# A change to a kernel

A Trainium2 kernel in raw Bass. Each change is traced through the code before it is run; then its result is given, and at the end why.

## The inputs

From the reference program:

~~~python
D_MODEL = 1024
BATCH = 1
SEQ = 256
DEPTH = 1
DEC_BATCH = 1
DEC_SEQ = 32
PAST_LEN = 256
CHUNK = 64
EPS = 1e-6
D_POOL = D_MODEL // 2
POOL_WINDOWS = (2, 4, 8, 16)
POOL_GROUPS = len(POOL_WINDOWS)
POOL_GW = D_POOL // POOL_GROUPS
POOL_OUT_GW = D_MODEL // POOL_GROUPS
POOL_PAD = max(POOL_WINDOWS) - 1
D_CONV = D_MODEL // 2
CONV_WIDTH = 31
CONV_PAD = CONV_WIDTH - 1
N_EXPERTS = 32
TOP_K = 4
D_FF = D_MODEL
SWIGLU_LIMIT = 7.0
SWIGLU_ALPHA = 1.702
D_IN = D_POOL + 2 * D_CONV
kernel_name = "hybrid_pool_conformer_moe_stream_step"
_drawn_inputs = setup_inputs
def setup_inputs(seed: int = 0) -> dict:
    key = jax.random.key(seed)
    ks = jax.random.split(key, 32)
    f32 = jnp.float32
    def nrm(k, shape, scale):
        return jax.random.normal(k, shape, f32) * scale
    D = D_MODEL
    return {
        "x_prompt": nrm(ks[0], (BATCH, SEQ, D), 1.0),
        "x_sample": nrm(ks[1], (DEC_BATCH, DEC_SEQ, D), 1.0),
        "state_pool": nrm(ks[2], (DEPTH, DEC_BATCH, POOL_PAD, D_POOL), 1.0),
        "state_conv": nrm(ks[3], (DEPTH, DEC_BATCH, CONV_PAD, D_CONV), 1.0),
        "c_prompt": nrm(ks[4], (BATCH, D), 1.0),
        "c_sample": nrm(ks[5], (DEC_BATCH, D), 1.0),
        "norm1_g": 1.0 + nrm(ks[6], (DEPTH, D), 0.02),
        "norm2_g": 1.0 + nrm(ks[7], (DEPTH, D), 0.02),
        "final_g": 1.0 + nrm(ks[8], (D,), 0.02),
        "w_ada": nrm(ks[9], (DEPTH, D, 6 * D), 0.3 * D ** -0.5),
        "b_ada": nrm(ks[10], (DEPTH, 6 * D), 0.02),
        "w_in": nrm(ks[11], (DEPTH, D, D_IN), D ** -0.5),
        "pool_w": nrm(ks[12], (DEPTH, POOL_GROUPS, POOL_GW, POOL_OUT_GW), POOL_GW ** -0.5),
        "pool_scale": 1.0 + nrm(ks[13], (DEPTH, D), 0.02),
        "conv_dw": nrm(ks[14], (DEPTH, CONV_WIDTH, D_CONV), CONV_WIDTH ** -0.5),
        "conv_b": nrm(ks[15], (DEPTH, D_CONV), 0.02),
        "conv_ln_g": 1.0 + nrm(ks[16], (DEPTH, D_CONV), 0.02),
        "conv_ln_b": nrm(ks[17], (DEPTH, D_CONV), 0.02),
        "conv_w_out": nrm(ks[18], (DEPTH, D_CONV, D), D_CONV ** -0.5),
        "gate_w": nrm(ks[19], (DEPTH, D, 2 * D), D ** -0.5),
        "gate_b": nrm(ks[20], (DEPTH, 2 * D), 0.02),
        "w_out": nrm(ks[21], (DEPTH, D, D), D ** -0.5),
        "router_w": nrm(ks[22], (DEPTH, D, N_EXPERTS), D ** -0.5),
        "router_b": nrm(ks[23], (DEPTH, N_EXPERTS), 0.01),
        "exp_w_gate": nrm(ks[24], (DEPTH, N_EXPERTS, D, D_FF), D ** -0.5),
        "exp_b_gate": nrm(ks[25], (DEPTH, N_EXPERTS, D_FF), 0.01),
        "exp_w_up": nrm(ks[26], (DEPTH, N_EXPERTS, D, D_FF), D ** -0.5),
        "exp_b_up": nrm(ks[27], (DEPTH, N_EXPERTS, D_FF), 0.01),
        "exp_w_down": nrm(ks[28], (DEPTH, N_EXPERTS, D_FF, D), D_FF ** -0.5),
        "exp_b_down": nrm(ks[29], (DEPTH, N_EXPERTS, D), 0.01),
    }
def setup_inputs(seed=0):
    import zlib
    import numpy as np
    out = dict(_drawn_inputs(seed))
    spreads = {}
    factors = {'state_pool': 3.946,
     'norm2_g': 4.665,
     'final_g': 8.887,
     'pool_scale': 7.116,
     'conv_b': 8.0,
     'conv_ln_g': 8.0,
     'conv_ln_b': 8.0,
     'gate_b': 8.0,
     'router_b': 4.356,
     'exp_b_gate': 31.609,
     'exp_b_up': 32.96,
     'exp_b_down': 64.0}
    for name, (base, spread) in spreads.items():
        noise = np.random.default_rng([zlib.crc32(name.encode()), seed]).standard_normal(out[name].shape)
        drawn = base * np.exp(spread * noise) if base else spread * noise
        out[name] = __import__('jax').numpy.asarray(drawn.astype(out[name].dtype))
    for name, factor in factors.items():
        out[name] = (out[name] * factor).astype(out[name].dtype)
    return out
~~~

## The kernel

This version passes the check below. Parts that the changes do not touch are left out, as marked.

~~~python
from contextlib import ExitStack
import concourse.bass as bass
from concourse import mybir
F32 = mybir.dt.float32
I32 = mybir.dt.int32
ALU = mybir.AluOpType
ACT = mybir.ActivationFunctionType
AX = mybir.AxisListType.X
P = 128
D = 1024
KD = D // P
NP_TOK, NS_TOK = 256, 32
TOK = NP_TOK + NS_TOK
TT = 3
ROWS = [P, P, NS_TOK]
EPS = 1e-6
WINDOWS = (2, 4, 8, 16)
POOL_PAD = max(WINDOWS) - 1
WIDTH = 31
CONV_PAD = WIDTH - 1
DC = D // 2
CT = DC // P
E = 32
TOPK = 4
LIMIT = 7.0
FAR = 3.4028234e38
ALPHA = 1.702
SLOTS = 64
MAX_ITEMS_E = -(-TOK // SLOTS)
MAX_ITEMS = E + TOPK * TOK // SLOTS
N_TAB = MAX_ITEMS + 2
HALF = 512
PSEG = [(POOL_PAD, 0, NP_TOK), (2 * POOL_PAD + NP_TOK, NP_TOK, NS_TOK)]
CSEG = [(CONV_PAD, 0, NP_TOK), (2 * CONV_PAD + NP_TOK, NP_TOK, NS_TOK)]
PEXT = TOK + 2 * POOL_PAD
CEXT = TOK + 2 * CONV_PAD
CW = CEXT - CONV_PAD
RING = 12
SLOT = 2 * D
PIECES = 12
FRONT = ([("ada", 0, k) for k in range(KD)] + [("in", c, 0) for c in (4, 2, 5, 3, 0, 1)]
         + [piece for c in range(8) for piece in (("gate", c, 0), ("ada", 1 + c // 4, 2 * c % 8), ("ada", 1 + c // 4, 2 * c % 8 + 1))]
         + [("pool", 0, 0)] + [("conv", h, 0) for h in range(2)] + [("out", q, h) for q in range(2) for h in range(2)])
N_FRONT = len(FRONT)
F_END = -(-N_FRONT // RING) * RING
USES = [len([f for f in range(N_FRONT) if f % RING == s]) for s in range(RING)]
CONV_SPLIT = 18
STATES_AT, MEAN_AT, VAR_AT = (1, 2), 5, 7
WO_BANK = (5, 6, 4, 5)
ACC_BANK = (4, 7, 6, 5, 4, 7)
BC_BANK = (None, 4, 7)
C_N1, C_GB, C_PS, C_CB, C_LG, C_LB, N_COLS = 0, 8, 24, 32, 36, 40, 44
def build(nc, x_prompt, x_sample, state_pool, state_conv, c_prompt, c_sample, norm1_g, norm2_g, final_g,
          w_ada, b_ada, w_in, pool_w, pool_scale, conv_dw, conv_b, conv_ln_g, conv_ln_b, conv_w_out,
          gate_w, gate_b, w_out, router_w, router_b, exp_w_gate, exp_b_gate, exp_w_up, exp_b_up,
          exp_w_down, exp_b_down, y_prompt, y_sample, new_pool_p, new_conv_p, new_pool_s, new_conv_s):
    with ExitStack() as ctx:
        def sb(name, shape, dt=F32):
            return ctx.enter_context(nc.sbuf_tensor(name, shape, dt))
        def sem(name):
            return ctx.enter_context(nc.semaphore(name))
        ring = sb("ring", [P, RING, SLOT])
        x = sb("x", [P, TT, D])
        h2 = sb("h2", [P, TT, D])
        ident = sb("ident", [P, P])
        before = sb("before", [P, P])
        ones = sb("ones", [P, P])
        slot_no = sb("slot_no", [P, 2, SLOTS])
        pick = sb("pick", [P, 2, P])
        ada_sel = sb("ada_sel", [12, 12, 32])
        bada = sb("bada", [12, HALF])
        n2rows = sb("n2rows", [64, HALF])
        stage = sb("stage", [N_COLS, P])
        c_stage = sb("c_stage", [2 * KD, P])
        c_cols = sb("c_cols", [P, 2 * KD])
# ... lines 76 to 91 left out
        base = sb("base", [P, 2, E + 1])
# ... lines 93 to 99 left out
        def view(start, *shape):
            n = 1
            for s in shape:
                n *= s
            a = arena[:, start:start + n]
            if len(shape) == 2:
                a = a.rearrange("p (a b) -> p a b", b=shape[1])
            return a
# ... lines 108 to 114 left out
        rows = view(12276, 3, HALF)
# ... lines 116 to 122 left out
        g1b = view(0, 2, D)
        a2b = view(2304, 2, D)
        sh2b = view(4352, 2, D)
        g2b = view(9216, 2, D)
# ... lines 127 to 147 left out
        bank = [ctx.enter_context(nc.psum_tensor(f"bank{i}", [P, HALF], F32)) for i in range(8)]
# ... lines 149 to 158 left out
        n2_ld = sem("n2_ld")
# ... lines 160 to 164 left out
        const = sem("const")
# ... lines 166 to 180 left out
        ada_mm = sem("ada_mm")
        rows_ready = sem("rows_ready")
# ... lines 183 to 192 left out
        a2rows = sem("a2rows")
# ... lines 194 to 207 left out
        pm_mm = sem("pm_mm")
        pm_ev = sem("pm_ev")
        cm_mm = sem("cm_mm")
        cm_ev = sem("cm_ev")
        merged_ready = sem("merged_ready")
        h2_zero = sem("h2_zero")
        bc_mm = sem("bc_mm")
        bc_ev = sem("bc_ev")
        wo_mm = sem("wo_mm")
        wo_ev = sem("wo_ev")
        x2_ready = sem("x2_ready")
        ssq2 = sem("ssq2")
        sqrt_ready = sem("sqrt_ready")
        mean2 = sem("mean2")
# ... lines 222 to 259 left out
        scat_add = sem("scat_add")
        col_ready = sem("col_ready")
        ssq3 = sem("ssq3")
        sqrt3 = sem("sqrt3")
        y_ready = sem("y_ready")
        stored = sem("stored")
        wada_v = w_ada[0].rearrange("(k p) n -> k p n", p=P)
        win_v = w_in[0].rearrange("(k p) n -> p k n", p=P)
        gate_v = gate_w[0].rearrange("(k p) n -> p k n", p=P)
        poolw_v = pool_w[0].rearrange("g c o -> c g o")
        convw_v = conv_w_out[0].rearrange("(k p) n -> p k n", p=P)
        wout_v = w_out[0].rearrange("(k p) n -> p k n", p=P)
        wg_v = exp_w_gate[0].rearrange("e (k p) n -> e p k n", p=P)
# ... lines 273 to 287 left out
        def front_ready(eng, f):
            eng.wait_ge(slot_ld[f % RING], 16 * (f // RING + 1))
        first_of = {}
        for f, (kind, a, b) in enumerate(FRONT):
# ... lines 292 to 297 left out
        def turned(eng, t, half):
            eng.wait_ge(h2T_mm, 2 * t + 1 + half)
            if t < 2:
                src = bank[2 * t + half][:, :].rearrange("p (k n) -> p k n", n=P)
                dst = h2T[:, 4 * half:4 * half + 4, P * t:P * (t + 1)]
            else:
                src = bank[(7, 3)[half]][:, 0:4 * NS_TOK].rearrange("p (k n) -> p k n", n=NS_TOK)
                dst = h2T_s[:, 4 * half:4 * half + 4, :]
            if half == 0:
                nc.scalar.activation(dst, src, ACT.Copy).then_inc(h2T_ev[0], 1)
            else:
                nc.vector.tensor_copy(dst, src).then_inc(h2T_ev[1], 1)
        block = ctx.enter_context(nc.Block())
        @block.sync
        def _(sp):
            sp.dma_start(x[:, 0:2, :], x_prompt[0].rearrange("(t p) d -> p t d", p=P)).then_inc(x_ld, 16)
            sp.dma_start(x[0:NS_TOK, 2, :], x_sample[0]).then_inc(x_ld, 16)
            for f in range(N_FRONT):
                if f >= RING:
                    sp.wait_ge(piece_used, f - RING + 1)
                src, dst = front_piece(f)
                sp.dma_start(dst, src).then_inc(slot_ld[f % RING], 16)
            def expert(e, last_use):
                for i in range(PIECES):
                    sp.wait_ge(piece_used, last_use(i))
                    w = (wg_v, wu_v, wd_v)[i // 4]
                    sp.dma_start(ring[:, i, :].rearrange("p (k n) -> p k n", k=2),
                                 w[e][:, 2 * (i % 4):2 * (i % 4) + 2, :]).then_inc(slot_ld[i], 16)
            expert(0, lambda i: max(f for f in range(N_FRONT) if f % RING == i) + 1)
            sp.wait_ge(base_ready, 1)
            with sp.Fori(1, E) as e:
                at = sp.value_load(base_i[0:1, bass.ds(e, 1)], min_val=1, max_val=MAX_ITEMS)
                expert(e, lambda i: at * PIECES + (F_END - PIECES + i + 1))
            sp.dma_start(fgb, final_g.rearrange("(a d) -> a d", a=1).broadcast_to([P, D])).then_inc(fg_ld, 16)
            for t in range(TT):
                sp.wait_ge(y_ready, t + 1)
                dst = y_sample[0] if t == 2 else y_prompt[0, P * t:P * (t + 1), :]
                sp.dma_start(dst, ybuf[0:ROWS[t], t, :]).then_inc(stored, 16)
            sp.wait_ge(stored, 16 * (4 + TT))
        @block.gpsimd
        def _(pool):
            g = nc.gpsimd
            n = [0]
            def step(ins):
                n[0] += 1
                ins.then_inc(chain_p, 1)
                pool.wait_ge(chain_p, n[0])
            step(g.memset(ident[:, :], 0.0))
            g.affine_select(out=ident[:, :], in_=ident[:, :], compare_op=ALU.not_equal, fill=1.0, base=0,
                            pattern=[[-1, P]], channel_multiplier=1).then_inc(const, 1)
            g.memset(ones[:, :], 1.0).then_inc(const, 1)
            g.memset(cT[:, :, :], 0.0).then_inc(const, 1)
            step(g.memset(ada_sel[:, :, :], 0.0))
            g.affine_select(out=ada_sel[:, :, :], in_=ada_sel[:, :, :], compare_op=ALU.not_equal, fill=1.0,
                            base=0, pattern=[[-1, 12], [0, 32]], channel_multiplier=1).then_inc(const, 1)
            g.memset(up_ext[:, :, 0:POOL_PAD], 0.0).then_inc(const, 1)
            step(g.memset(before[:, :], 1.0))
            g.affine_select(out=before[:, :], in_=before[:, :], compare_op=ALU.is_gt, fill=0.0, base=0,
                            pattern=[[1, P]], channel_multiplier=-1).then_inc(const, 1)
            step(g.memset(pick[:, :, :], 0.0))
            for j in range(4):
                ins = g.affine_select(out=pick[:, :, :], in_=pick[:, :, :], compare_op=ALU.not_equal, fill=1.0,
                                      base=-32 * j, pattern=[[-1, 2], [0, P]], channel_multiplier=1)
                step(ins) if j < 3 else ins.then_inc(const, 1)
            step(g.iota(slot_i[:, :, :], pattern=[[0, 2], [1, SLOTS]], base=0, channel_multiplier=0))
            step(g.tensor_copy(slot_no[:, :, :], slot_i[:, :, :]))
            step(g.iota(part_i, pattern=[[0, SLOTS]], base=0, channel_multiplier=1))
            step(g.tensor_copy(part_no[:, :], part_i))
            for w in range(CT):
                step(g.tensor_scalar(invc[:, w, :], slot_no[:, 0, 0:16], 1.0, float(WINDOWS[w]), ALU.add, ALU.min))
            g.memset(dwc[:, :, :], 0.0).then_inc(const, 1)
            for w in range(CT):
                pool.wait_ge(pu_ready, w + 1)
# ... lines 371 to 405 left out
        def _(act):
            a = nc.scalar
            for at, src in ((0, c_prompt[0]), (KD, c_sample[0])):
                act.dma_start(c_stage[at:at + KD, :], src.rearrange("(k p) -> k p", p=P)).then_inc(c_ld, 16)
            small = [(C_N1, norm1_g[0], 8), (C_GB, gate_b[0], 16), (C_PS, pool_scale[0], 8), (C_CB, conv_b[0], 4),
                     (C_LG, conv_ln_g[0], 4), (C_LB, conv_ln_b[0], 4)]
            for at, src, k in small:
                act.dma_start(stage[at:at + k, :], src.rearrange("(k p) -> k p", p=P)).then_inc(cols_ld, 16)
            act.dma_start(bada[:, :], b_ada[0].rearrange("(k n) -> k n", n=HALF)).then_inc(ada_ld, 16)
            act.dma_start(dw_stage, conv_dw[0]).then_inc(dw_ld, 16)
            act.dma_start(pool_stage[0], state_pool[0, 0]).then_inc(st_ld, 16)
# ... lines 417 to 421 left out
            for j in range(2):
                for gg in range(2):
                    act.dma_start(n2rows[32 * j + gg:32 * j + gg + 1, :], n2[:, j, :]).then_inc(n2_ld, 16)
            act.dma_start(rw[:, :, :], router_w[0].rearrange("(k p) e -> p k e", p=P)).then_inc(router_ld, 16)
            act.dma_start(rb[:, :], router_b[0:1, :]).then_inc(router_ld, 16)
# ... lines 427 to 432 left out
            a.activation(stat[:, 4:7], stat[:, 8:11], ACT.Sqrt).then_inc(sqrt_ready, 1)
            act.wait_ge(ada_mm, 1)
            a.activation(rows[:, 0, :], bank[4][:, :], ACT.Copy).then_inc(rows_ready, 1)
            act.wait_ge(stT, 1)
            act.wait_ge(xn_ready, 3)
            act.wait_ge(xT, KD)
            a.activation(up_ext[:, :, NP_TOK + POOL_PAD:NP_TOK + 2 * POOL_PAD],
                         bank[6][:, 0:CT * 32].rearrange("p (c n) -> p c n", n=32)[:, :, 0:POOL_PAD],
                         ACT.Copy).then_inc(hist_ready, 1)
            a.activation(uc_ext[:, :, NP_TOK + CONV_PAD:NP_TOK + 2 * CONV_PAD],
                         bank[6][:, 128:128 + CT * 32].rearrange("p (c n) -> p c n", n=32)[:, :, 0:CONV_PAD],
                         ACT.Copy).then_inc(hist_ready, 1)
            for n in range(12):
                if n in (0, 1, 4, 5):
# ... lines 447 to 456 left out
            for n in range(2 * KD):
# ... lines 458 to 460 left out
                if n in STATES_AT:
                    for i in range(2 * (n - STATES_AT[0]), 2 * (n - STATES_AT[0]) + 2):
                        act.wait_ge(outT, i + 1)
                        a.activation(out_stage[i], bank[6 + i % 2][0:(POOL_PAD, CONV_PAD)[i // 2], :],
                                     ACT.Copy).then_inc(out_ev, 1)
                elif n == STATES_AT[1] + 1:
                    for i, dst in enumerate((new_pool_p, new_pool_s, new_conv_p, new_conv_s)):
                        act.wait_ge(out_ev, i + 1)
                        act.dma_start(dst[0, 0], out_stage[i]).then_inc(stored, 16)
                elif n == MEAN_AT:
                    act.wait_ge(mean_mm, 1)
                    act.wait_ge(u_ready, CT)
                    a.activation(ln_mean, bank[6][:, 0:CW], ACT.Copy, scale=1.0 / DC).then_inc(mean_ready, 1)
                    act.wait_ge(cen_ready, 1)
                    a.activation(tmp[:, :, :], yc[:, :, :], ACT.Square).then_inc(sq_ready, 1)
                elif n == VAR_AT:
                    act.wait_ge(chain_a, 1)
                    a.activation(ln_mean, ln_var, ACT.Sqrt).then_inc(std_ready, 1)
                elif n == VAR_AT + 1:
                    act.wait_ge(yn_ready, 1)
                    for c in range(CT):
                        a.activation(tmp[:, c, :], yc[:, c, :], ACT.Sigmoid, scale=cols[:, C_LG + c:C_LG + c + 1],
                                     bias=cols[:, C_LB + c:C_LB + c + 1]).then_inc(zsig_ready, 1)
            for b in (1, 2):
                act.wait_ge(ada_mm, b + 1)
                a.activation(rows[:, b, :], bank[4 + b - 1][:, :], ACT.Copy).then_inc(rows_ready, 1)
            def spread(b):
                for i in range(8):
                    j, gg = i % 4, i // 4
                    act.wait_ge(bc_mm, 8 * (b - 1) + i + 1)
                    if i == 0:
                        act.wait_ge(merged_ready, KD)
                    src = bank[j][:, :] if gg == 0 else bank[BC_BANK[b]][32 * j:32 * j + 32, :]
                    dst = ((g1b, sh2b) if b == 1 else (a2b, g2b))[j // 2]
                    a.activation(dst[0:(P, NS_TOK)[gg], gg, HALF * (j % 2):HALF * (j % 2 + 1)], src,
                                 ACT.Copy).then_inc(bc_ev, 1)
            spread(1)
            for t in range(TT):
                r = ROWS[t]
                for hh in range(2):
                    act.wait_ge(x2_ready, 2 * t + hh + 1)
                    a.activation(h2[0:r, t, HALF * hh:HALF * (hh + 1)], x[0:r, t, HALF * hh:HALF * (hh + 1)],
                                 ACT.Square, accum_out=stat[0:r, 12 + 3 * hh + t:13 + 3 * hh + t]).then_inc(ssq2, 1)
                act.wait_ge(mean2, 2 + t)
                a.activation(stat[:, 4 + t:5 + t], stat[:, 8 + t:9 + t], ACT.Sqrt).then_inc(sqrt_ready, 1)
                if t == 0:
                    spread(2)
                    act.wait_ge(stored, 64)
                turned(act, t, 0)
            act.dma_start(bd_rows, exp_b_down[0]).then_inc(bd_ld, 16)
            act.wait_ge(logit_mm, 1)
            for j, src in enumerate((exp_b_gate, exp_b_up)):
                act.dma_start(bias_table[:, j, :], src[0]).then_inc(bias_ld, 16)
            act.wait_ge(shifted, 1)
            a.activation(rt[:, 5, :, :], rt[:, 4, :, :], ACT.Exp).then_inc(exp_ready, 1)
            act.wait_ge(wT_mm, 1)
            a.activation(wT[0:E, :], bank[6][0:E, 0:TOK], ACT.Copy).then_inc(wT_ev, 1)
            act.wait_ge(xg_mm, 1)
            a.activation(xg, bank[0][:, :], ACT.Copy).then_inc(xg_ev, 1)
            for i in range(2 * TT):
                r = ROWS[i // 2]
                act.wait_ge(accb_mm, i + 1)
                a.activation(acc[0:r, i // 2, HALF * (i % 2):HALF * (i % 2 + 1)], bank[ACC_BANK[i]][0:r, :],
                             ACT.Copy).then_inc(acc_init, 1)
                if i == 1:
                    act.wait_ge(xgT_mm, 1)
                    a.activation(xgT, bank[1][:, :], ACT.Copy).then_inc(xgT_ev, 1)
            for free in (y_ev, ohwT_ev):
                act.sem_inc(free, 1)
            act.wait_ge(base_ready, 1)
            items = act.value_load(base_i[0:1, E:E + 1], min_val=E, max_val=MAX_ITEMS)
            with act.Fori(0, items) as n:
                act.wait_ge(gate_read, n + 2)
                a.activation(gsig, gmin, ACT.Sigmoid, scale=ALPHA).then_inc(gsig_ready, 1)
                act.wait_ge(xg_mm, n + 2)
                a.activation(xg, bank[0][:, :], ACT.Copy).then_inc(xg_ev, 1)
                act.wait_ge(xgT_mm, n + 2)
                a.activation(xgT, bank[1][:, :], ACT.Copy).then_inc(xgT_ev, 1)
                act.wait_ge(ohwT_mm, n + 2)
                a.activation(ohwT, bank[1][:, 0:TT * P], ACT.Copy).then_inc(ohwT_ev, 1)
                act.wait_ge(y_mm, n + 1)
                a.activation(ysb, bank[5][:, :], ACT.Copy).then_inc(y_ev, 1)
            for t in range(TT):
                r = ROWS[t]
# ... lines 545 to 550 left out
        def _(dve):
            v = nc.vector
            n = [0]
            def step(ins):
                n[0] += 1
                ins.then_inc(chain_v, 1)
                dve.wait_ge(chain_v, n[0])
            def rstd(sums, count):
                ins = v.tensor_scalar(stat[:, 8:11], sums, 1.0 / D, EPS, ALU.mult, ALU.add)
                ins.then_inc(mean2, 1)
                dve.wait_ge(sqrt_ready, count)
                step(v.reciprocal(stat[:, 4:7], stat[:, 4:7]))
            step(v.memset(stat[:, :], 0.0))
            v.memset(n2rows[:, :], 0.0).then_inc(zeroed, 1)
            dve.wait_ge(cT1, 1)
            v.tensor_copy(c_cols[:, :], bank[5][:, 0:2 * KD]).then_inc(c_cols_ready, 1)
            dve.wait_ge(csig_ready, 1)
            dve.wait_ge(c_cols_ready, 1)
            dve.wait_ge(const, 3)
            v.tensor_tensor(cT[:, :, 0:2], c_cols[:, :].rearrange("p (g k) -> p k g", g=2),
                            csig[:, :].rearrange("p (g k) -> p k g", g=2), ALU.mult).then_inc(cT_ready, 1)
            dve.wait_ge(ssq, TT)
            rstd(stat[:, 0:3], 1)
            for t in range(TT):
                r = ROWS[t]
                v.tensor_scalar(h2[0:r, t, :], x[0:r, t, :], stat[0:r, 4 + t:5 + t], None, ALU.mult).then_inc(xn_ready, 1)
            for k in range(KD):
                dve.wait_ge(xT, k + 1)
                v.tensor_copy(hT[:, k, :], bank[k % 4][:, 0:TOK]).then_inc(xT_ev, 1)
            dve.wait_ge(colT, 1)
            v.tensor_copy(cols[:, :], bank[5][:, 0:N_COLS]).then_inc(cols_ready, 1)
            dve.wait_ge(cols_ready, 1)
            v.memset(uc_ext[:, :, 0:CONV_PAD], 0.0).then_inc(hist0_ready, 1)
            dve.wait_ge(const, 8)
            v.reciprocal(invc[:, :, :], invc[:, :, :]).then_inc(mod_ready, 1)
            dve.wait_ge(modT, 1)
            modv = bank[7][:, :].rearrange("p (r j m) -> p j r m", r=4, m=32)
            four = "p (j r g) -> p j r g"
            step(v.tensor_copy(shc[:, :].rearrange(four, j=2, g=2), modv[:, 0:2, :, 0:2]))
            step(v.tensor_copy(scc[:, :].rearrange(four, j=2, g=2), modv[:, 2:4, :, 0:2]))
            for gg in range(2):
                s = scc[:, :].rearrange("p (k g) -> p g k", g=2)[:, gg, :]
                ins = v.scalar_tensor_tensor(out=s, in0=s, scalar=1.0, in1=cols[:, C_N1:C_N1 + KD],
                                             op0=ALU.add, op1=ALU.mult)
                step(ins) if gg == 0 else ins.then_inc(mod_ready, 1)
            dve.wait_ge(mod_ready, 2)
            dve.wait_ge(xT_ev, KD)
            for k in range(KD):
                for gg, (t0, m) in enumerate(((0, NP_TOK), (NP_TOK, NS_TOK))):
                    ins = v.tensor_scalar(hT[:, k, t0:t0 + m], hT[:, k, t0:t0 + m], scc[:, 2 * k + gg:2 * k + gg + 1],
                                          shc[:, 2 * k + gg:2 * k + gg + 1], ALU.mult, ALU.add)
                ins.then_inc(hT_ready, 1)
            dve.wait_ge(dwT, 1)
            dve.wait_ge(const, 8)
            v.tensor_copy(dwc[:, :, 0:WIDTH], bank[5][:, 0:CT * 32].rearrange("p (c n) -> p c n", n=32)[:, :, 0:WIDTH]) \
                .then_inc(dw_ready, 1)
            dve.wait_ge(hist_ready, 2)
            dve.wait_ge(hist0_ready, 1)
            steps = [0]
            def glu(tiles):
                for c in tiles:
                    m_in = c + 2 if c < 2 else c + 4
                    dve.wait_ge(in_mm, m_in + 1)
                    dve.wait_ge(sig_ready, c + 1)
                    for c0, t0, m in CSEG:
                        ins = v.tensor_tensor(uc_ext[:, c, c0:c0 + m], bank[m_in % 4][:, t0:t0 + m],
                                              sig_g[:, c, t0:t0 + m], ALU.mult)
                    ins.then_inc(u_ready, 1)
# ... lines 619 to 644 left out
            dve.wait_ge(var_mm, 1)
            v.tensor_scalar(ln_var, bank[7][:, 0:CW], 1.0 / DC, EPS, ALU.mult, ALU.add).then_inc(chain_a, 1)
            dve.wait_ge(std_ready, 1)
            step(v.reciprocal(ln_mean, ln_mean))
# ... lines 649 to 660 left out
                for (c0, t0, m) in ((0, 0, NP_TOK), (NP_TOK + CONV_PAD, NP_TOK, NS_TOK)):
                    ins = v.tensor_tensor(act_c[:, c, t0:t0 + m], yc[:, c, c0:c0 + m], tmp[:, c, c0:c0 + m], ALU.mult)
            ins.then_inc(act_c_ready, 1)
            dve.wait_ge(act_c_ready, 1)
            dve.wait_ge(out_ev, 4)
            v.memset(h2[:, 2, :], 0.0).then_inc(h2_zero, 1)
            dve.wait_ge(gate_ev, 2 * KD)
            for m in range(KD):
                dve.wait_ge(pm_mm, m + 1)
                v.scalar_tensor_tensor(out=merged[:, m, :], in0=bank[m % 4][:, 0:TOK],
                                       scalar=cols[:, C_PS + m:C_PS + m + 1], in1=gates[:, m, :],
                                       op0=ALU.mult, op1=ALU.mult).then_inc(pm_ev, 1)
            dve.wait_ge(pm_ev, KD)
            for m in range(KD):
                dve.wait_ge(cm_mm, m + 1)
                v.tensor_tensor(gates[:, KD + m, :], bank[m % 4][:, 0:TOK], gates[:, KD + m, :], ALU.mult).then_inc(cm_ev, 1)
                dve.wait_ge(cm_ev, m + 1)
                v.tensor_tensor(merged[:, m, :], merged[:, m, :], gates[:, KD + m, :], ALU.add).then_inc(merged_ready, 1)
            dve.wait_ge(rows_ready, 3)
            dve.wait_ge(n2_ld, 64)
            v.scalar_tensor_tensor(out=rows[0:64, 2, :], in0=rows[0:64, 2, :], scalar=1.0, in1=n2rows[:, :],
                                   op0=ALU.add, op1=ALU.mult).then_inc(a2rows, 1)
            dve.wait_ge(h2_zero, 1)
            for t in range(TT):
                r, gg = ROWS[t], t // 2
                for hh in range(2):
                    i = 2 * t + hh
                    cs = slice(HALF * hh, HALF * (hh + 1))
                    part = view(13812 + HALF * hh, HALF)[0:r, :]
                    src = bank[6][32 * hh:32 * hh + 32, :] if t == 2 else bank[WO_BANK[i]][:, :]
                    if i == 0:
                        dve.wait_ge(bc_ev, 8)
                    dve.wait_ge(wo_mm, i + 1)
                    v.tensor_tensor(part, src, g1b[0:r, gg, cs], ALU.mult).then_inc(wo_ev, 1)
                    dve.wait_ge(wo_ev, i + 1)
                    v.tensor_tensor(x[0:r, t, cs], x[0:r, t, cs], part, ALU.add).then_inc(x2_ready, 1)
                dve.wait_ge(ssq2, 2 * t + 2)
                step(v.tensor_tensor(stat[:, t:t + 1], stat[:, 12 + t:13 + t], stat[:, 15 + t:16 + t], ALU.add))
                v.tensor_scalar(stat[:, 8 + t:9 + t], stat[:, t:t + 1], 1.0 / D, EPS, ALU.mult, ALU.add).then_inc(mean2, 1)
                dve.wait_ge(sqrt_ready, 2 + t)
                step(v.reciprocal(stat[:, 4 + t:5 + t], stat[:, 4 + t:5 + t]))
                if t == 0:
                    dve.wait_ge(bc_ev, 10)
                elif t == 2:
                    dve.wait_ge(bc_ev, 14)
                step(v.scalar_tensor_tensor(out=h2[0:r, t, :], in0=x[0:r, t, :], scalar=stat[0:r, 4 + t:5 + t],
                                            in1=a2b[0:r, gg, :], op0=ALU.mult, op1=ALU.mult))
                v.tensor_tensor(h2[0:r, t, :], h2[0:r, t, :], sh2b[0:r, gg, :], ALU.add).then_inc(h2_ready, 1)
                if t == 0:
                    step(v.memset(logit[:, :, :], 0.0))
                    dve.wait_ge(stored, 64)
                turned(dve, t, 1)
            def wide(ap):
                return ap.broadcast_to([P, TT, E])
            dve.wait_ge(logit_mm, 1)
# ... lines 716 to 724 left out
            step(ins)
            v.tensor_tensor(rt[:, 7, :, :], rt[:, 0, :, :], logit[:, :, :], ALU.not_equal).then_inc(sel_ready, 1)
            dve.wait_ge(sel_ready, 1)
            dve.wait_ge(exp_ready, 1)
# ... lines 729 to 746 left out
            def one_hot():
                for t in range(TT):
                    ins = v.tensor_scalar(oh[:, t, :], slot_no[:, 0, :], item_col[:, 0, t:t + 1], None, ALU.is_equal)
                ins.then_inc(oh_ready, 1)
# ... lines 751 to 774 left out
            step(v.tensor_scalar(first[:, :], first[:, :], float(SLOTS), None, ALU.mult))
            v.tensor_scalar(mine[:, :], part_no[:, :], 0.0, None, ALU.is_equal).then_inc(mine_ready, 1)
            v.tensor_copy(owner_i[:, :], owner[0:1, :]).then_inc(owner_ready, 1)
            dve.wait_ge(owner_ready, 1)
            items = dve.value_load(base_i[0:1, E:E + 1], min_val=E, max_val=MAX_ITEMS)
            def add_back(tiles, count):
                dve.wait_ge(scat_mm, count)
                for t in tiles:
                    r = ROWS[t]
                    for hh in range(2):
                        cs = slice(HALF * hh, HALF * (hh + 1))
                        src = bank[5][32 * hh:32 * hh + 32, :] if t == 2 else bank[6 + hh][:, :]
                        ins = v.tensor_tensor(acc[0:r, t, cs], acc[0:r, t, cs], src, ALU.add)
                ins.then_inc(scat_add, 1)
            with dve.Fori(0, items) as n_e:
# ... lines 790 to 802 left out
                dve.wait_ge(gate_done, n_e + 1)
                v.tensor_scalar(gmin, bank[3][:, :], LIMIT, None, ALU.min).then_inc(gate_read, 1)
                add_back((0, 2), n_e * 2 + 1)
                dve.wait_ge(gsig_ready, n_e + 1)
# ... lines 807 to 813 left out
                v.scalar_tensor_tensor(out=acts, in0=ucl, scalar=1.0, in1=gsig,
                                       op0=ALU.add, op1=ALU.mult).then_inc(act_ready, 1)
                dve.wait_ge(actT_mm, n_e + 1)
                v.tensor_copy(actT, bank[2][:, :]).then_inc(actT_ev, 1)
                v.tensor_scalar(mine[:, :], part_no[:, :], owner[0:E, bass.ds(n_e + 1, 1)], None,
                                ALU.is_equal).then_inc(mine_ready, 1)
            add_back((0, 2), items * 2 + 1)
            add_back((1,), items * 2 + 2)
            dve.wait_ge(scat_add, items * 2 + 3)
            for t in range(TT):
                r = ROWS[t]
                step(v.tensor_tensor(acc[0:r, t, :], acc[0:r, t, :], g2b[0:r, t // 2, :], ALU.mult))
                v.tensor_tensor(acc[0:r, t, :], acc[0:r, t, :], x[0:r, t, :], ALU.add).then_inc(ssq3, 1)
            dve.wait_ge(ssq3, TT)
            dve.wait_ge(sqrt3, TT)
            rstd(stat[:, 20:23], 2 + TT)
# ... lines 830 to 835 left out
        def _(pe):
            mm, tr = nc.tensor.matmul, nc.tensor.transpose
            pe.wait_ge(const, 4)
            pe.wait_ge(c_ld, 32)
            tr(bank[5][:, 0:2 * KD], c_stage[:, :], ident[0:2 * KD, 0:2 * KD]).then_inc(cT1, 1)
            def modulation(b, out, ks, used_before=0):
                for k in ks:
                    f = ada_piece[(b, k)]
                    front_ready(pe, f)
                    for j in range(4):
                        ins = mm(out[32 * j:32 * j + 32, :], cT[:, k, :], ring[:, f % RING, HALF * j:HALF * (j + 1)],
                                 start=(k == 0), stop=(k == KD - 1), skip_group_check=True)
                        if k == ks[0] and j == 0 and used_before:
                            ins.then_inc(piece_used, used_before)
                    ins.then_inc(ada_mm if k == KD - 1 else piece_used, 1)
                    if k == KD - 3:
                        for j in range(4):
# ... lines 853 to 870 left out
            modulation(0, bank[4], range(6, KD))
            pe.wait_ge(rows_ready, 1)
            for r in range(4):
                ins = tr(bank[7][:, P * r:P * (r + 1)], rows[:, 0, P * r:P * (r + 1)], ident[:, :])
            ins.then_inc(modT, 1)
            pe.wait_ge(xT_ev, KD)
            for n in range(12):
# ... lines 878 to 880 left out
                if n >= 4:
                    m = n - 4
                    if m in (0, 1, 4, 5):
                        pe.wait_ge(sig_ready, (m if m < 2 else m - 2) + 1)
                    elif m < 8:
                        pe.wait_ge(u_ready, (m - 2 if m < 4 else m - 4) + 1)
                for k in range(KD):
                    if n == 0:
# ... lines 889 to 952 left out
            for m in range(KD):
# ... lines 954 to 958 left out
                mm(bank[m % 4][:, 0:TOK], w[:, m // 2, P * (m % 2):P * (m % 2 + 1)], pooled[:, m // 2, :],
                   start=True, stop=True).then_inc(pm_mm, 1)
            pe.wait_ge(act_c_ready, 1)
            for m in range(KD):
# ... lines 963 to 965 left out
                if m >= 4:
                    pe.wait_ge(cm_ev, m - 3)
                else:
                    pe.wait_ge(pm_ev, m + 5)
                for c in range(CT):
                    ins = mm(bank[m % 4][:, 0:TOK], w[:, c, P * (m % 4):P * (m % 4 + 1)], act_c[:, c, :],
                             start=(c == 0), stop=(c == CT - 1))
                    if c == 0 and m == 0:
                        ins.then_inc(piece_used, 2)
                    elif c == 0 and m == 4:
                        ins.then_inc(piece_used, 1)
                ins.then_inc(cm_mm, 1)
            def broadcast(b):
                for i in range(8):
                    j, gg = i % 4, i // 4
                    rt_ = slice(32 * j, 32 * j + 32)
                    if gg == 0:
                        out, m = bank[j][:, :], P
                        pe.wait_ge(cm_ev if b == 1 else bc_ev, (5 if b == 1 else 1) + j)
                    else:
                        out, m = bank[BC_BANK[b]][rt_, :], NS_TOK
                    mm(out, pick[rt_, gg, 0:m], rows[rt_, b, :], start=True, stop=True,
                       skip_group_check=True).then_inc(bc_mm, 1)
            pe.wait_ge(const, 8)
            pe.wait_ge(rows_ready, 3)
            broadcast(1)
            pe.wait_ge(merged_ready, KD)
            f = first_of[("out", 0)]
            for t in range(2):
                for hh in range(2):
                    i = 2 * t + hh
                    if t == 1 and hh == 0:
                        pe.wait_ge(bc_ev, 8)
                        pe.wait_ge(wo_ev, 1)
                    for k in range(KD):
                        if k % 4 == 0:
                            front_ready(pe, f + 2 * (k // 4) + hh)
                        w = front_piece(f + 2 * (k // 4) + hh)[1]
                        ins = mm(bank[WO_BANK[i]][:, :], merged[:, k, P * t:P * (t + 1)], w[:, k % 4, :],
                                 start=(k == 0), stop=(k == KD - 1))
                        if i == 0 and k == 0:
                            ins.then_inc(piece_used, 1)
                    ins.then_inc(wo_mm, 1)
                if t == 0:
                    pe.wait_ge(a2rows, 1)
                    broadcast(2)
            def turn(t):
                r = ROWS[t]
                pe.wait_ge(h2_ready, t + 1)
                pe.wait_ge(bc_ev, 16)
                for half in range(2):
                    for k in range(4 * half, 4 * half + 4):
                        out = bank[2 * t + half if t < 2 else (7, 3)[half]][:, r * (k % 4):r * (k % 4 + 1)]
                        ins = tr(out, h2[0:r, t, P * k:P * (k + 1)], ident[0:r, 0:r])
                        if t == 1 and k == 0:
                            ins.then_inc(piece_used, 2 + F_END - N_FRONT - 1)
                    ins.then_inc(h2T_mm, 1)
            def logits(t):
                r = ROWS[t]
                out = bank[4][0:r, E * t:E * (t + 1)]
                for half in range(2):
                    pe.wait_ge(h2T_ev[half], t + 1)
                for k in range(KD):
                    lhs = h2T[:, k, P * t:P * t + r] if t < 2 else h2T_s[:, k, :]
                    mm(out, lhs, rw[:, k, :], start=(k == 0), stop=False)
                return mm(out, ones[0:1, 0:r], rb[:, :], start=False, stop=True)
# ... lines 1032 to 1063 left out
            ins.then_inc(wT_mm, 1)
            def gather(n_next, before_used=None):
                pe.wait_ge(oh_ready, n_next + 1)
                if not isinstance(n_next, int):
                    pe.wait_ge(xg_ev, n_next)
                for t in range(TT):
                    for hh in range(2):
                        ins = mm(bank[0][64 * hh:64 * hh + 64, :], oh[:, t, :],
                                 h2[:, t, HALF * hh:HALF * (hh + 1)], start=(t == 0), stop=(t == TT - 1),
                                 skip_group_check=True)
                        if t == 0 and hh == 0 and before_used:
                            ins.then_inc(before_used, 1)
                ins.then_inc(xg_mm, 1)
            def turn_tokens(n_next):
                pe.wait_ge(xg_ev, n_next + 1)
                for j in range(4):
                    ins = tr(bank[1][:, P * j:P * (j + 1)], xg[:, P * j:P * (j + 1)], ident[:, :])
                ins.then_inc(xgT_mm, 1)
            def product(out, lhs, n_i, c0, done, mid=None):
                for k in range(KD):
                    s = c0 + k // 2
# ... lines 1085 to 1093 left out
                    if k == 3 and mid:
                        mid()
                ins.then_inc(done, 1)
            def bias(out, row, before_used=None):
                for hh in range(2):
                    ins = mm(out[64 * hh:64 * hh + 64, :], mine[:, :],
                             bias_table[:, row, HALF * hh:HALF * (hh + 1)], start=True, stop=False, skip_group_check=True)
                    if hh == 0 and before_used:
                        ins.then_inc(before_used, 1)
            def half_of(buf, k):
                return buf[:, P * (k % 4) + 64 * (k // 4):P * (k % 4) + 64 * (k // 4) + 64]
            def scatter(tiles, group, before_used=None):
                if not isinstance(group, int):
                    pe.wait_ge(scat_add, group + 1)
                for t in tiles:
                    for hh in range(2):
                        out = bank[5][32 * hh:32 * hh + 32, :] if t == 2 else bank[6 + hh][:, :]
                        ins = mm(out, ohwT[64 * hh:64 * hh + 64, P * t:P * t + ROWS[t]],
                                 ysb[64 * hh:64 * hh + 64, :], start=True, stop=True, skip_group_check=True)
                        if hh == 0 and t == tiles[0] and before_used:
                            ins.then_inc(before_used, 1)
                ins.then_inc(scat_mm, 1)
# ... lines 1116 to 1153 left out
                def turn_ohw():
                    pe.wait_ge(ohw_ready, n + 1)
                    pe.wait_ge(xgT_ev, n + 2)
                    for t in range(TT):
                        ins = tr(bank[1][:, P * t:P * (t + 1)], ohw[:, t, :], ident[:, :])
                    ins.then_inc(ohwT_mm, 1)
# ... lines 1160 to 1164 left out
_INS = ["x_prompt", "x_sample", "state_pool", "state_conv", "c_prompt", "c_sample", "norm1_g", "norm2_g", "final_g",
# ... lines 1166 to 1168 left out
_OUTS = [(1, 256, 1024), (1, 32, 1024), (1, 1, 15, 512), (1, 1, 30, 512), (1, 1, 15, 512), (1, 1, 30, 512)]
def kernel(**inputs):
# ... lines 1171 to 1176 left out
    for name in _INS:
        a = _np.ascontiguousarray(inputs[name])
        arrays[f"in_{name}"] = a
        args.append(nc.dram_tensor(f"in_{name}", a.shape, _mybir.dt.from_np(a.dtype), kind="ExternalInput").ap())
    for i, shape in enumerate(_OUTS):
        args.append(nc.dram_tensor(f"out_{i}", shape, _mybir.dt.float32, kind="ExternalOutput").ap())
# ... lines 1183 to 1186 left out
~~~

## The check

Each version is built for the chip and then run in the instruction-level simulator with its race detector on. The run must end, and the outputs must be finite and agree with the reference within bounds. A version can fail by a data race, a semaphore race, a deadlock, NaN or inf, wrong values, a read of memory that it has not written, or a refusal by the build. The simulator fills memory that was never written with NaN and refuses most reads of bytes that still belong to an earlier tile.

## Change 1, to the kernel above

~~~diff
--- before.py
+++ after.py
@@ -48,7 +48,6 @@
 STATES_AT, MEAN_AT, VAR_AT = (1, 2), 5, 7
 WO_BANK = (5, 6, 4, 5)
 ACC_BANK = (4, 7, 6, 5, 4, 7)
-BC_BANK = (None, 4, 7)
 C_N1, C_GB, C_PS, C_CB, C_LG, C_LB, N_COLS = 0, 8, 24, 32, 36, 40, 44
 def build(nc, x_prompt, x_sample, state_pool, state_conv, c_prompt, c_sample, norm1_g, norm2_g, final_g,
           w_ada, b_ada, w_in, pool_w, pool_scale, conv_dw, conv_b, conv_ln_g, conv_ln_b, conv_w_out,
@@ -66,7 +65,6 @@
         before = sb("before", [P, P])
         ones = sb("ones", [P, P])
         slot_no = sb("slot_no", [P, 2, SLOTS])
-        pick = sb("pick", [P, 2, P])
         ada_sel = sb("ada_sel", [12, 12, 32])
         bada = sb("bada", [12, HALF])
         n2rows = sb("n2rows", [64, HALF])
@@ -211,8 +209,7 @@
         cm_ev = sem("cm_ev")
         merged_ready = sem("merged_ready")
         h2_zero = sem("h2_zero")
-        bc_mm = sem("bc_mm")
-        bc_ev = sem("bc_ev")
+        spread_ld = [sem("g1_sh2_ld"), sem("a2_g2_ld")]
         wo_mm = sem("wo_mm")
         wo_ev = sem("wo_ev")
         x2_ready = sem("x2_ready")
@@ -354,11 +351,6 @@
             step(g.memset(before[:, :], 1.0))
             g.affine_select(out=before[:, :], in_=before[:, :], compare_op=ALU.is_gt, fill=0.0, base=0,
                             pattern=[[1, P]], channel_multiplier=-1).then_inc(const, 1)
-            step(g.memset(pick[:, :, :], 0.0))
-            for j in range(4):
-                ins = g.affine_select(out=pick[:, :, :], in_=pick[:, :, :], compare_op=ALU.not_equal, fill=1.0,
-                                      base=-32 * j, pattern=[[-1, 2], [0, P]], channel_multiplier=1)
-                step(ins) if j < 3 else ins.then_inc(const, 1)
             step(g.iota(slot_i[:, :, :], pattern=[[0, 2], [1, SLOTS]], base=0, channel_multiplier=0))
             step(g.tensor_copy(slot_no[:, :, :], slot_i[:, :, :]))
             step(g.iota(part_i, pattern=[[0, SLOTS]], base=0, channel_multiplier=1))
@@ -484,17 +476,19 @@
             for b in (1, 2):
                 act.wait_ge(ada_mm, b + 1)
                 a.activation(rows[:, b, :], bank[4 + b - 1][:, :], ACT.Copy).then_inc(rows_ready, 1)
-            def spread(b):
-                for i in range(8):
-                    j, gg = i % 4, i // 4
-                    act.wait_ge(bc_mm, 8 * (b - 1) + i + 1)
-                    if i == 0:
-                        act.wait_ge(merged_ready, KD)
-                    src = bank[j][:, :] if gg == 0 else bank[BC_BANK[b]][32 * j:32 * j + 32, :]
-                    dst = ((g1b, sh2b) if b == 1 else (a2b, g2b))[j // 2]
-                    a.activation(dst[0:(P, NS_TOK)[gg], gg, HALF * (j % 2):HALF * (j % 2 + 1)], src,
-                                 ACT.Copy).then_inc(bc_ev, 1)
-            spread(1)
+            def spread(b, halves):
+                for j in halves:
+                    for gg, r in ((0, P), (1, NS_TOK)):
+                        dst = ((g1b, sh2b) if b == 1 else (a2b, g2b))[j // 2]
+                        act.dma_start(dst[0:r, gg, HALF * (j % 2):HALF * (j % 2 + 1)],
+                                      rows[32 * j + gg:32 * j + gg + 1, b, :].broadcast_to([r, HALF])) \
+                            .then_inc(spread_ld[b - 1], 16)
+            act.wait_ge(rows_ready, 3)
+            spread(1, (0, 1))
+            act.wait_ge(merged_ready, KD)
+            spread(1, (2, 3))
+            act.wait_ge(a2rows, 1)
+            spread(2, (0, 1, 2, 3))
             for t in range(TT):
                 r = ROWS[t]
                 for hh in range(2):
@@ -504,7 +498,6 @@
                 act.wait_ge(mean2, 2 + t)
                 a.activation(stat[:, 4 + t:5 + t], stat[:, 8 + t:9 + t], ACT.Sqrt).then_inc(sqrt_ready, 1)
                 if t == 0:
-                    spread(2)
                     act.wait_ge(stored, 64)
                 turned(act, t, 0)
             act.dma_start(bd_rows, exp_b_down[0]).then_inc(bd_ld, 16)
@@ -581,7 +574,7 @@
             v.tensor_copy(cols[:, :], bank[5][:, 0:N_COLS]).then_inc(cols_ready, 1)
             dve.wait_ge(cols_ready, 1)
             v.memset(uc_ext[:, :, 0:CONV_PAD], 0.0).then_inc(hist0_ready, 1)
-            dve.wait_ge(const, 8)
+            dve.wait_ge(const, 7)
             v.reciprocal(invc[:, :, :], invc[:, :, :]).then_inc(mod_ready, 1)
             dve.wait_ge(modT, 1)
             modv = bank[7][:, :].rearrange("p (r j m) -> p j r m", r=4, m=32)
@@ -601,7 +594,7 @@
                                           shc[:, 2 * k + gg:2 * k + gg + 1], ALU.mult, ALU.add)
                 ins.then_inc(hT_ready, 1)
             dve.wait_ge(dwT, 1)
-            dve.wait_ge(const, 8)
+            dve.wait_ge(const, 7)
             v.tensor_copy(dwc[:, :, 0:WIDTH], bank[5][:, 0:CT * 32].rearrange("p (c n) -> p c n", n=32)[:, :, 0:WIDTH]) \
                 .then_inc(dw_ready, 1)
             dve.wait_ge(hist_ready, 2)
@@ -689,7 +682,7 @@
                     part = view(13812 + HALF * hh, HALF)[0:r, :]
                     src = bank[6][32 * hh:32 * hh + 32, :] if t == 2 else bank[WO_BANK[i]][:, :]
                     if i == 0:
-                        dve.wait_ge(bc_ev, 8)
+                        dve.wait_ge(spread_ld[0], 16 * 8)
                     dve.wait_ge(wo_mm, i + 1)
                     v.tensor_tensor(part, src, g1b[0:r, gg, cs], ALU.mult).then_inc(wo_ev, 1)
                     dve.wait_ge(wo_ev, i + 1)
@@ -700,9 +693,7 @@
                 dve.wait_ge(sqrt_ready, 2 + t)
                 step(v.reciprocal(stat[:, 4 + t:5 + t], stat[:, 4 + t:5 + t]))
                 if t == 0:
-                    dve.wait_ge(bc_ev, 10)
-                elif t == 2:
-                    dve.wait_ge(bc_ev, 14)
+                    dve.wait_ge(spread_ld[1], 16 * 8)
                 step(v.scalar_tensor_tensor(out=h2[0:r, t, :], in0=x[0:r, t, :], scalar=stat[0:r, 4 + t:5 + t],
                                             in1=a2b[0:r, gg, :], op0=ALU.mult, op1=ALU.mult))
                 v.tensor_tensor(h2[0:r, t, :], h2[0:r, t, :], sh2b[0:r, gg, :], ALU.add).then_inc(h2_ready, 1)
@@ -975,27 +966,14 @@
                     elif c == 0 and m == 4:
                         ins.then_inc(piece_used, 1)
                 ins.then_inc(cm_mm, 1)
-            def broadcast(b):
-                for i in range(8):
-                    j, gg = i % 4, i // 4
-                    rt_ = slice(32 * j, 32 * j + 32)
-                    if gg == 0:
-                        out, m = bank[j][:, :], P
-                        pe.wait_ge(cm_ev if b == 1 else bc_ev, (5 if b == 1 else 1) + j)
-                    else:
-                        out, m = bank[BC_BANK[b]][rt_, :], NS_TOK
-                    mm(out, pick[rt_, gg, 0:m], rows[rt_, b, :], start=True, stop=True,
-                       skip_group_check=True).then_inc(bc_mm, 1)
-            pe.wait_ge(const, 8)
-            pe.wait_ge(rows_ready, 3)
-            broadcast(1)
             pe.wait_ge(merged_ready, KD)
             f = first_of[("out", 0)]
             for t in range(2):
                 for hh in range(2):
                     i = 2 * t + hh
-                    if t == 1 and hh == 0:
-                        pe.wait_ge(bc_ev, 8)
+                    if i == 0:
+                        pe.wait_ge(rows_ready, 3)
+                    elif i == 3:
                         pe.wait_ge(wo_ev, 1)
                     for k in range(KD):
                         if k % 4 == 0:
@@ -1006,13 +984,10 @@
                         if i == 0 and k == 0:
                             ins.then_inc(piece_used, 1)
                     ins.then_inc(wo_mm, 1)
-                if t == 0:
-                    pe.wait_ge(a2rows, 1)
-                    broadcast(2)
             def turn(t):
                 r = ROWS[t]
                 pe.wait_ge(h2_ready, t + 1)
-                pe.wait_ge(bc_ev, 16)
+                pe.wait_ge(cm_ev, KD)
                 for half in range(2):
                     for k in range(4 * half, 4 * half + 4):
                         out = bank[2 * t + half if t < 2 else (7, 3)[half]][:, r * (k % 4):r * (k % 4 + 1)]
~~~

### Trace

1. The diff, hunk by hunk.
 - `BC_BANK` goes; it named banks 4 and 7 for the small broadcasts.
 - `pick` ([P, 2, P], SBUF) goes.
 - Semaphores `bc_mm`, `bc_ev` go; the pair `spread_ld` comes.
 - Pool: the memset and four `affine_select` on `pick` go, with one `const` increment and four chain steps.
 - ACT: `spread` becomes DMAs from `rows` into `g1b`, `sh2b`, `a2b`, `g2b`, now all issued before the x2 loop; `spread(2)` leaves the `t == 0` branch.
 - DVE: two waits on `const` go from 8 to 7.
 - DVE: waits on `bc_ev` 8, 10, 14 become `spread_ld[0]` 128 and `spread_ld[1]` 128.
 - PE: `broadcast` and its waits go (`const` 8, `rows_ready` 3, `a2rows` 1, `cm_ev`, `bc_ev`); `rows_ready` 3 now stands at i == 0 and `wo_ev` 1 at i == 3; `turn` waits `cm_ev` KD in place of `bc_ev` 16.

2. `const`. The Pool increments are, in order: `ident` 1, `ones` 2, `cT` 3, `ada_sel` 4, `up_ext` 5, `before` 6, `dwc` 7. `dve.wait_ge(const, 7)` is therefore the full total, and it still covers `invc`, whose steps come before the `dwc` memset. `dve.wait_ge(const, 3)` and `pe.wait_ge(const, 4)` concern increments before the removed block, so they keep their meaning. The lost PE wait on 8 covered `pick`, now gone, and `before` and `ones`. PE still waits `merged_ready`, which DVE raises after its own `const` 7 wait, so those tables remain ordered.

3. Pool neighbours. After `before`'s `affine_select` comes `step(g.iota(slot_i...))`, which touches other bytes. The `step` helper counts in `n[0]`, so dropping four steps keeps value and wait equal.

4. Which row goes where? Formerly `pick[32j+q, gg, m]` is 1 where q equals gg (base -32j, pattern -1 over gg), so the product copied row 32j+gg of `rows[:, b, :]`. The new source is `rows[32 * j + gg:32 * j + gg + 1, b, :]`, the same row. The first trip, j=0 gg=0, writes `g1b[0:128, 0, 0:512]` from partition 0. A middle trip, j=2 gg=1, writes `sh2b[0:32, 1, 0:512]` from partition 65. The last, j=3 gg=1, writes 32 partitions at columns 512:1024 from partition 97. Destinations match the old ones.

5. Is the operand legal? Source and destination are SBUF, both F32, with no cast and no transpose, issued from ACT. A compute engine would need dim 0 to step one row, but this is a DMA. The Trainium skill on DMA allows a source that repeats (a broadcast) while each destination element is named once; that holds here. It does not speak separately of a step of 0 on SBUF partitions, so a residual risk at the builder remains. Each DMA has at most 128 runs of 2 KiB, far from the descriptor limit.

6. Are the source rows complete when the DMAs read them? For b=1 ACT waits `rows_ready` 3, which counts all three of its copies. For b=2 rows 0:64 are rewritten by DVE, `.then_inc(a2rows, 1)`, and ACT waits `a2rows` 1 first. Partitions 64, 65, 96, 97 of b=2 come from the copies alone. DVE's rewrite of `rows[0:64, 2, :]` may overlap the b=1 DMAs, but those read `rows[:, 1, :]`, other bytes.

7. Completion counts. Each `spread_ld` entry gets 4 × 2 = 8 DMAs of 16, so 128. Two DMAs in flight on one semaphore would make a partial wait unsound, as the Trainium skill warns on DMA. Only the total is waited on: `16 * 8` in both places. No other increment reaches it.

8. Do the readers wait? The first `g1b` read waits `spread_ld[0]` 128, covering `sh2b` as well. The first `a2b` read, at t == 0, waits `spread_ld[1]` 128, covering every later `a2b` row, and `g2b`, read on DVE at the end. The removed `bc_ev` 14 at t == 2 is subsumed.

9. Do the new writes strike live arena data? `g1b` is words 0..2047, `a2b` 2304..4351, `sh2b` 4352..6399, `g2b` 9216..11263, `rows` 12276..13811, `part` from 13812. `sh2b` still follows `merged_ready` KD. `a2b` and `g2b` follow `a2rows`, which DVE issues after the merge. Formerly `spread(2)` could run while the t=1 output products read `merged`, and `spread(1)` before any of them, so `merged` lies outside all four. `out_stage` was likewise still being stored then, since `stored` 64 was awaited only after both spreads.

10. `g1b` is the one moved ahead of `merged_ready`. Who lived in words 0..2047? The view lines are left out. The 2304-word gap up to `a2b` is 8 × 288, the size of `hT`. If it is `hT`, its last readers are the gate products, which finish before `ada_mm` 3 in PE order, hence before `rows_ready` 3. If it were `gates` or `pooled`, the DMA would race with the merge. The split of halves (0, 1) from (2, 3) agrees with `hT`, but the printed lines do not prove it.

11. PSUM. Bank 5 for i=0 was last read by ACT copying rows b=2; `pe.wait_ge(rows_ready, 3)` closes it. Bank 4 for i=2 held b=1, read before the same count. Bank 6 for i=1 held the mean and `out_stage` transposes; DVE passed `mean_ready` and `out_ev` 4 before `merged_ready`. Bank 5 again at i=3 follows `wo_ev` 1, the read of i=0.

12. `turn`. t=0 writes banks 0 and 1, t=1 banks 2 and 3. The last readers are the `cm` products m=4..7, closed by `cm_ev` KD. t=2 uses bank 7, which the broadcast no longer touches; its variance read preceded `act_c_ready`, which PE awaited. Bank 3's reuse at t=2 follows `h2_ready` 3 in DVE order, as the untouched lines arrange it.

13. Could the waits form a cycle? ACT now stands at `a2rows` before the x2 loop. DVE reaches `a2rows` from `merged_ready`, `rows_ready` 3 and `n2_ld` 64, the latter issued by ACT much earlier. DVE then needs `spread_ld[0]`, already issued by ACT, and `wo_mm` 1, for which PE needs only `merged_ready`, `rows_ready` and weights. `piece_used` had no increment inside `broadcast`. No cycle appears.

14. Reuse of `rows` after the DMAs: later writers of those arena words follow `h2_ready` 1, which follows `spread_ld[1]` 128, so all reads have landed.

15. Forecast: nothing printed fails. The riskiest new access is the early DMA into `g1b`, closed by `act.wait_ge(rows_ready, 3)` provided `hT` held those words; next is the SBUF partition broadcast at the builder. A pass is expected; a data race would be the likeliest failure.

Verdict before the run: it passes the check (chance of passing: 80 in 100).

### Result

The version was refused by the build.

~~~text
ValueError: Cannot broadcast partition dimension for SBTensorHandle or PSumTensorHandle
  line 1158, in kernel: build(nc, *args)
  line 397, in build: @block.scalar
  line 487, in _: spread(1, (0, 1))
  line 484, in spread: rows[32 * j + gg:32 * j + gg + 1, b, :].broadcast_to([r, HALF])) \
~~~

## Trying a fix

Steps 5 and 15 name the risk that came true: line 484 broadcasts the one-partition slice of `rows` to `[r, HALF]`, which the builder refuses, first reached from line 487, `spread(1, (0, 1))`. The repair tried here reaches 128 and 32 partitions by DMAs whose SBUF sources repeat no partition.

~~~diff
--- before.py
+++ after.py
@@ -477,11 +477,17 @@
                 act.wait_ge(ada_mm, b + 1)
                 a.activation(rows[:, b, :], bank[4 + b - 1][:, :], ACT.Copy).then_inc(rows_ready, 1)
+            spread_n = [0, 0]
             def spread(b, halves):
+                dst = ((g1b, sh2b) if b == 1 else (a2b, g2b))[halves[0] // 2]
                 for j in halves:
-                    for gg, r in ((0, P), (1, NS_TOK)):
-                        dst = ((g1b, sh2b) if b == 1 else (a2b, g2b))[j // 2]
-                        act.dma_start(dst[0:r, gg, HALF * (j % 2):HALF * (j % 2 + 1)],
-                                      rows[32 * j + gg:32 * j + gg + 1, b, :].broadcast_to([r, HALF])) \
-                            .then_inc(spread_ld[b - 1], 16)
+                    for gg in range(2):
+                        act.dma_start(dst[0:1, gg, HALF * (j % 2):HALF * (j % 2 + 1)],
+                                      rows[32 * j + gg:32 * j + gg + 1, b, :]).then_inc(spread_ld[b - 1], 16)
+                        spread_n[b - 1] += 1
+                for w in (1, 2, 4, 8, 16, 32, 64):
+                    act.wait_ge(spread_ld[b - 1], 16 * spread_n[b - 1])
+                    groups = 2 if w < NS_TOK else 1
+                    act.dma_start(dst[w:2 * w, 0:groups, :], dst[0:w, 0:groups, :]).then_inc(spread_ld[b - 1], 16)
+                    spread_n[b - 1] += 1
             act.wait_ge(rows_ready, 3)
             spread(1, (0, 1))
@@ -489,5 +495,6 @@
             spread(1, (2, 3))
             act.wait_ge(a2rows, 1)
-            spread(2, (0, 1, 2, 3))
+            spread(2, (0, 1))
+            spread(2, (2, 3))
             for t in range(TT):
                 r = ROWS[t]
@@ -683,5 +690,5 @@
                     src = bank[6][32 * hh:32 * hh + 32, :] if t == 2 else bank[WO_BANK[i]][:, :]
                     if i == 0:
-                        dve.wait_ge(spread_ld[0], 16 * 8)
+                        dve.wait_ge(spread_ld[0], 16 * 22)
                     dve.wait_ge(wo_mm, i + 1)
                     v.tensor_tensor(part, src, g1b[0:r, gg, cs], ALU.mult).then_inc(wo_ev, 1)
@@ -694,5 +701,5 @@
                 step(v.reciprocal(stat[:, 4 + t:5 + t], stat[:, 4 + t:5 + t]))
                 if t == 0:
-                    dve.wait_ge(spread_ld[1], 16 * 8)
+                    dve.wait_ge(spread_ld[1], 16 * 22)
                 step(v.scalar_tensor_tensor(out=h2[0:r, t, :], in0=x[0:r, t, :], scalar=stat[0:r, 4 + t:5 + t],
                                             in1=a2b[0:r, gg, :], op0=ALU.mult, op1=ALU.mult))
~~~

Four seed copies fill partition 0 of each destination. Seven doublings reach 128 partitions for group 0; five of them carry group 1 to 32. Each waits for all earlier DMAs on its semaphore. Two destinations give 22 DMAs, or 352, which both Vector waits now ask for. No source repeats a partition. The risk left is the early write to `g1b`, safe only if its words likely held `hT`, and any use of removed names in left-out lines. Chance of passing: 80 in 100.

The patched version passed the check.

The pass confirms that the doubling copies build and that 22 DMAs, 352, fit both Vector waits; the patched version was not run on a chip. It cures the fault and keeps the matmul broadcast off PE and PSUM. It gives up independent DMAs: ACT waits before each doubling, so copies to one destination form a chain. That `g1b` lies over `hT` stays a guess at left-out lines; the pass only shows no race reported there.

## Why change 1 failed

`broadcast_to([r, HALF])` asks dim 0 to grow from 1 to r. On an SBUF handle that dim is the partition, and the builder refuses to widen it; the rule comes from the builder's message. Before the change no such request was made for these rows: the `pick` matmul carried each row to the partitions of a PSUM bank, and ACT copied it from there.

On a chip. The build refuses this version, so no program exists and nothing reaches a chip.

The trace in hindsight. Step 5 went wrong. It asked the right question of the right line, then leaned on a skill rule on repeated DMA sources ("a source that repeats (a broadcast)"), which says what a DMA may read, not what the builder lets an SBUF handle express. It left a "residual risk" at the builder, and step 15 ranked that below a race on `g1b`.

The printed code offered a contrast: `final_g.rearrange("(a d) -> a d", a=1).broadcast_to([P, D])` widens dim 0, but of a DRAM tensor. `wide(ap)` broadcasts to `[P, TT, E]`; its arguments are not printed, so it lends no support to a partition broadcast of SBUF. The explicit rule appears only in the message, so before the run this was a strong suspicion rather than a proof.

The count in step 7, 8 DMAs and 128, is right for that version. The ordering questions of steps 9 and 10 were not reached there. The patched version still writes `g1b` before `merged_ready` and passed with the race detector on, which agrees with step 10's reading of the order but does not prove which view held those words.

To carry over. When a change replaces an on-chip copy across partitions by a DMA with `broadcast_to`, check which memory the source handle is in: this builder refuses to broadcast the partition dimension of an SBUF or PSUM tensor, while a DRAM source, as in the `final_g` load, was accepted.
